# A change to a kernel

A Trainium2 kernel in Tile. Each change is traced through the code before it is run; then its result is given, and at the end why.

## The inputs

From the reference program:

~~~python
D_MODEL = 1024
BATCH = 1
SEQ = 256
DEPTH = 2
HEAD_DIM = 64
A_Q_HEADS = 6
A_KV_HEADS = 2
WINDOW = 128
B_HEADS = 6
MOBA_BLOCK = 256
MOBA_TOPK = 3
MOBA_Q_CHUNK = 64
C_HEADS = 12
FOX_Q_BLOCK = 128
MEM_HEADS = 4
MEM_LEN = 256
EVEN_MIX = (A_Q_HEADS + B_HEADS + MEM_HEADS) * HEAD_DIM
ODD_MIX = (C_HEADS + MEM_HEADS) * HEAD_DIM
EVEN_SPLIT = [A_Q_HEADS * HEAD_DIM, A_KV_HEADS * HEAD_DIM, A_KV_HEADS * HEAD_DIM,
              B_HEADS * HEAD_DIM, B_HEADS * HEAD_DIM, B_HEADS * HEAD_DIM,
              MEM_HEADS * HEAD_DIM, EVEN_MIX]
ODD_SPLIT = [C_HEADS * HEAD_DIM, C_HEADS * HEAD_DIM, C_HEADS * HEAD_DIM, C_HEADS,
             MEM_HEADS * HEAD_DIM, ODD_MIX]
EVEN_IN = sum(EVEN_SPLIT)
ODD_IN = sum(ODD_SPLIT)
N_ALIBI = A_Q_HEADS + B_HEADS
EPS = 1e-6
NEG = -1e30
SCALE = HEAD_DIM ** -0.5
kernel_name = 'hybrid_swa_moba_fox_memory_trunk'
_drawn_inputs = setup_inputs
def setup_inputs(seed: int = 0) -> dict:
    key = jax.random.key(seed)
    ks = jax.random.split(key, 18)
    NE = (DEPTH + 1) // 2
    NO = DEPTH // 2
    D = D_MODEL
    f32 = jnp.float32
    def w(k, shape, fan_in):
        return jax.random.normal(k, shape, f32) * fan_in ** -0.5
    def gain(k, shape):
        return 1.0 + 0.02 * jax.random.normal(k, shape, f32)
    return {
        'x': jax.random.normal(ks[0], (BATCH, SEQ, D), f32),
        'mem': jax.random.normal(ks[1], (BATCH, MEM_LEN, D), f32),
        'e_norm': gain(ks[2], (NE, D)),
        'e_w_in': w(ks[3], (NE, D, EVEN_IN), D),
        'e_qk_norm': gain(ks[4], (NE, 6, HEAD_DIM)),
        'e_sinks': 0.5 * jax.random.normal(ks[5], (NE, A_Q_HEADS), f32),
        'e_mem_norm': gain(ks[6], (NE, D)),
        'e_w_mem_kv': w(ks[7], (NE, D, 2 * MEM_HEADS * HEAD_DIM), D),
        'e_w_out': w(ks[8], (NE, EVEN_MIX, D), EVEN_MIX),
        'o_norm': gain(ks[9], (NO, D)),
        'o_w_in': w(ks[10], (NO, D, ODD_IN), D),
        'o_qk_norm': gain(ks[11], (NO, 4, HEAD_DIM)),
        'o_b_f': jax.random.uniform(ks[12], (NO, C_HEADS), f32, 1.0, 3.0),
        'o_mem_norm': gain(ks[13], (NO, D)),
        'o_w_mem_kv': w(ks[14], (NO, D, 2 * MEM_HEADS * HEAD_DIM), D),
        'o_w_out': w(ks[15], (NO, ODD_MIX, D), ODD_MIX),
    }
def setup_inputs(seed=0):
    import zlib
    import numpy as np
    out = dict(_drawn_inputs(seed))
    spreads = {}
    factors = {'e_norm': 8.0,
     'e_qk_norm': 8.0,
     'e_sinks': 59.08,
     'e_mem_norm': 8.0,
     'o_norm': 7.442,
     'o_qk_norm': 8.0,
     'o_mem_norm': 8.0}
    for name, (base, spread) in spreads.items():
        noise = np.random.default_rng([zlib.crc32(name.encode()), seed]).standard_normal(out[name].shape)
        drawn = base * np.exp(spread * noise) if base else spread * noise
        out[name] = __import__('jax').numpy.asarray(drawn.astype(out[name].dtype))
    for name, factor in factors.items():
        out[name] = (out[name] * factor).astype(out[name].dtype)
    return out
~~~

## The kernel

This version passes the check below.

~~~python
import math
from contextlib import ExitStack
import concourse.bass as bass
import concourse.tile as tile
from concourse import mybir
from concourse.masks import make_identity
from concourse._compat import with_exitstack
F32 = mybir.dt.float32
F32R = mybir.dt.float32r
AF = mybir.ActivationFunctionType
ALU = mybir.AluOpType
AX = mybir.AxisListType
PSUM = bass.MemoryType.PSUM
P = 128
D = 1024
HD = 64
EPS = 1e-6
BIG = 1e30
NKT = D // P
PIECE_KT = 2
NPIECE = NKT // PIECE_KT
W_BUFS = 4
HOIST = 400
PT_BUFS = 3
SQ_BUFS = 2
POST = 0
U_BUFS = {1: 4, 2: 6}
KL_BUFS = {1: 2, 2: 3}
FAST = ("z1", "mem1")
RAW_BUFS = 3
SLOPES = [2.0 ** (-8.0 * h / 12.0) for h in range(1, 13)]
class Chunk:
    def __init__(self, name, act, srcs, post, order=None, perm=False):
        self.name, self.act, self.srcs, self.post = name, act, srcs, post
        self.n = sum(s[2] for s in srcs)
        self.kts = order or [(2 * i, 2 * i + 1) for i in range(NPIECE)]
        self.perm = perm
        self.acc = None
@with_exitstack
def tile_hybrid_trunk(
    ctx: ExitStack,
    tc: tile.TileContext,
    x, mem, e_norm, e_w_in, e_qk_norm, e_sinks, e_mem_norm, e_w_mem_kv, e_w_out,
    o_norm, o_w_in, o_qk_norm, o_b_f, o_mem_norm, o_w_mem_kv, o_w_out, out,
):
    nc = tc.nc
    x, mem, out = x[0], mem[0], out[0]
    e_w_in, e_w_mem_kv, e_w_out = e_w_in[0], e_w_mem_kv[0], e_w_out[0]
    o_w_in, o_w_mem_kv, o_w_out = o_w_in[0], o_w_mem_kv[0], o_w_out[0]
    const = ctx.enter_context(tc.tile_pool(name="const", bufs=1))
    big = ctx.enter_context(tc.tile_pool(name="big", bufs=1))
    wp = ctx.enter_context(tc.tile_pool(name="wp", bufs=W_BUFS))
    qkp = ctx.enter_context(tc.tile_pool(name="qkp", bufs=2))
    wk = ctx.enter_context(tc.tile_pool(name="wk", bufs=2))
    st = ctx.enter_context(tc.tile_pool(name="st", bufs=3))
    ps_acc = ctx.enter_context(tc.tile_pool(name="ps_acc", bufs=2, space=PSUM))
    ps_at = ctx.enter_context(tc.tile_pool(name="ps_at", bufs=4, space=PSUM))
    nc.scalar.preload_act_table_set("natural_log_exp_and_others")
    ident = const.tile([P, P], F32, name="ident")
    make_identity(nc, ident)
    xt = big.tile([P, 2, D], F32, tag="x", name="xt")
    memt = big.tile([P, 2, D], F32, tag="zm", name="memt")
    rows_a = const.tile([P, P], F32, name="rows_a")
    rows_b = const.tile([P, P], F32, name="rows_b")
    nc.vector.memset(rows_a, 0.0)
    nc.scalar.dma_start(rows_a[0:8, :], e_norm[0].rearrange("(k p) -> k p", p=P))
    nc.vector.memset(rows_b, 0.0)
    sink = const.tile([P, 6], F32, name="sink")
    bfc = const.tile([P, 12], F32, name="bfc")
    warm = wk.tile([P, 512], F32, tag="p", name="warm", bufs=4)
    nc.vector.memset(warm, 0.0)
    def small_loads():
        for half in range(2):
            nc.gpsimd.dma_start(rows_b[0:6, half * HD:(half + 1) * HD], e_qk_norm[0])
            nc.gpsimd.dma_start(rows_b[6:10, half * HD:(half + 1) * HD], o_qk_norm[0])
        for j, v in enumerate((e_mem_norm, o_norm, o_mem_norm)):
            nc.gpsimd.dma_start(rows_b[10 + 8 * j:18 + 8 * j, :],
                                v[0].rearrange("(k p) -> k p", p=P))
        nc.gpsimd.dma_start(sink, e_sinks[0:1, :].broadcast_to([P, 6]))
        nc.gpsimd.dma_start(bfc, o_b_f[0:1, :].broadcast_to([P, 12]))
    def newconst(shape, name, value):
        tl = const.tile(shape, F32, name=name)
        nc.gpsimd.memset(tl, value)
        return tl
    ones_c = newconst([P, 1], "ones_c", 1.0)
    cs_aq = const.tile([P, 8], F32, name="cs_aq")
    cs_bq = const.tile([P, 6], F32, name="cs_bq")
    for h in range(6):
        nc.gpsimd.memset(cs_aq[:, h:h + 1], SLOPES[h] ** 2 / HD)
        nc.gpsimd.memset(cs_bq[:, h:h + 1], SLOPES[6 + h] ** 2 / HD)
    nc.gpsimd.memset(cs_aq[:, 6:8], 1.0 / HD)
    cs_one = newconst([P, 8], "cs_one", 1.0 / HD)
    gcol = const.tile([P, 34], F32, name="gcol")
    gn0 = const.tile([P, 8], F32, name="gn0")
    gq = const.tile([P, 10], F32, name="gq")
    mask_b = const.tile([P, 384], F32, name="mask_b")
    mask_a = const.tile([P, 384], F32, name="mask_a")
    mask_c = const.tile([P, 384], F32, name="mask_c")
    tri = const.tile([P, P], F32, name="tri")
    ones = const.tile([P, P], F32, name="ones")
    esel = const.tile([P, 12], F32R, name="esel")
    def causal(tl, fill):
        nc.gpsimd.affine_select(tl[:, 0:128], tl[:, 0:128], pattern=[[-1, 128]],
                                compare_op=ALU.is_ge, fill=fill, base=0, channel_multiplier=1)
        nc.gpsimd.affine_select(tl[:, 128:384], tl[:, 128:384], pattern=[[-1, 256]],
                                compare_op=ALU.is_ge, fill=fill, base=128, channel_multiplier=1)
    def build_consts():
        di = wk.tile([P, 384], mybir.dt.int32, tag="sq", bufs=SQ_BUFS, name="di")
        nc.gpsimd.iota(di[:, 0:128], pattern=[[-1, 128]], base=0, channel_multiplier=1)
        nc.gpsimd.iota(di[:, 128:384], pattern=[[-1, 256]], base=128, channel_multiplier=1)
        nc.gpsimd.tensor_copy(mask_b, di)
        causal(mask_b, BIG)
        nc.gpsimd.tensor_copy(mask_a, mask_b)
        nc.gpsimd.affine_select(mask_a[:, 128:384], mask_a[:, 128:384], pattern=[[1, 256]],
                                compare_op=ALU.is_gt, fill=BIG, base=0, channel_multiplier=-1)
        nc.gpsimd.memset(mask_c, 0.0)
        causal(mask_c, BIG)
        nc.gpsimd.memset(ones, 1.0)
        nc.gpsimd.affine_select(tri, ones, pattern=[[1, P]], compare_op=ALU.is_ge,
                                fill=0.0, base=0, channel_multiplier=-1)
        es = wk.tile([P, 4, 12], F32, tag="sq", bufs=SQ_BUFS, name="es")
        for j in range(4):
            nc.gpsimd.memset(es[:, j, :], 1.0)
            nc.gpsimd.affine_select(es[:, j, :], es[:, j, :], pattern=[[1, 12]],
                                    compare_op=ALU.is_equal, fill=0.0, base=32 * j,
                                    channel_multiplier=-1)
        esf = wk.tile([P, 12], F32, tag="ob", name="esf")
        nc.vector.tensor_reduce(esf, es.rearrange("p j h -> p h j"), axis=AX.X, op=ALU.add)
        nc.vector.tensor_copy(esel, esf)
    def build_gains(rows, dst):
        g_ps = ps_at.tile([P, 512], F32, tag="at", name="g_ps")
        nc.tensor.transpose(g_ps[:, 0:P], rows, ident)
        nc.vector.tensor_copy(dst, g_ps[:, 0:dst.shape[-1]])
    T = {}
    def rsqrt_(v, n, name):
        y = st.tile([P, n], F32, tag="rs_y", name=f"y_{name}")
        t = st.tile([P, n], F32, tag="rs_t", name=f"t_{name}")
        nc.scalar.activation(y, v, AF.Ln)
        nc.scalar.activation(y, y, AF.Exp, scale=-0.5)
        nc.vector.tensor_mul(t, y, y)
        nc.vector.scalar_tensor_tensor(t, t, -0.5, v, op0=ALU.mult, op1=ALU.mult)
        r = st.tile([P, n], F32, tag="rs_r", name=f"r_{name}")
        nc.vector.scalar_tensor_tensor(r, t, 1.5, y, op0=ALU.add, op1=ALU.mult)
        return r
    class Rms:
        def __init__(self, src, name):
            ss = st.tile([P, 2], F32, tag="ss1", name=f"ss_{name}")
            for t in range(2):
                junk = wk.tile([P, D], F32, tag="sq", bufs=SQ_BUFS, name=f"sq_{name}_{t}")
                nc.scalar.activation(junk, src[:, t, :], AF.Square, accum_out=ss[:, t:t + 1])
            self.finish(ss, name)
        def finish(self, ss, name):
            v = st.tile([P, 2], F32, tag="v1", name=f"v_{name}")
            nc.vector.tensor_scalar(v, ss, 1.0 / D, EPS, op0=ALU.mult, op1=ALU.add)
            self.ev = const.tile([P, 2], F32, name=f"ev_{name}")
            nc.vector.tensor_scalar_mul(self.ev, v, HD * EPS)
            y = rsqrt_(v, 2, name)
            self.r = const.tile([P, 2], F32, name=f"r_{name}")
            nc.vector.tensor_copy(self.r, y)
            self.nr = const.tile([P, 2], F32, name=f"nr_{name}")
            nc.vector.tensor_scalar_mul(self.nr, y, -1.0)
    def split_from(hi, lo, src):
        nc.scalar.copy(hi, src)
        nc.vector.tensor_sub(lo, src, hi.bitcast(F32))
    def pair_tiles(tag, name):
        return (big.tile([P, NKT, 256], F32R, tag=tag + "h", name=name + "_hi"),
                big.tile([P, NKT, 256], F32R, tag=tag + "l", name=name + "_lo"))
    def gain_split(hT, items):
        for k, src, g in items:
            hi = nc.scalar.activation(hT[0][:, k, :], src, AF.Copy, scale=g)
        for k, src, g in items:
            nc.vector.scalar_tensor_tensor(hT[1][:, k, :], src, g, hT[0][:, k, :].bitcast(F32),
                                           op0=ALU.mult, op1=ALU.subtract)
        return hi
    def turn(src, k0, name):
        tp = ps_at.tile([P, 2, 256], F32, tag="at", name=f"tp_{name}_{k0}")
        for t in range(2):
            for j in range(2):
                nc.tensor.transpose(tp[:, j, t * P:(t + 1) * P],
                                    src[:, t, (k0 + j) * P:(k0 + j + 1) * P], ident)
        return tp
    def turn_x0(hT, t, k0):
        tp = ps_at.tile([P, 4, P], F32, tag="at", name=f"tp_x0_{t}_{k0}")
        for j in range(4):
            nc.tensor.transpose(tp[:, j, :], xt[:, t, (k0 + j) * P:(k0 + j + 1) * P], ident)
        tt = slice(t * P, (t + 1) * P)
        return gain_split([y[:, :, tt] for y in hT],
                          [(k0 + j, tp[:, j, :], gn0[:, k0 + j:k0 + j + 1]) for j in range(4)])
    def turn_x1(hT, k0):
        tp = turn(xt, k0, "x1")
        return gain_split(hT, [(k0 + j, tp[:, j, :], gcol[:, 18 + k0 + j:19 + k0 + j])
                               for j in range(2)])
    pieces = []
    def add_chunk(c):
        for i in range(NPIECE):
            pieces.append((c, i))
    state = {"dma": 0, "prep": 0}
    raws, preps = {}, {}
    def emit_dma(i):
        c, p = pieces[i]
        k0, k1 = c.kts[p]
        raw = wp.tile([P, PIECE_KT, 512], F32, tag="raw", name=f"raw_{c.name}_{p}", bufs=RAW_BUFS)
        raws[i] = raw
        at = 0
        for w, c0, n in c.srcs:
            cols, to = slice(c0, c0 + n), slice(at, at + n)
            at += n
            if c.perm and k0 == 0:
                for hf in range(2):
                    nc.sync.dma_start(
                        raw[hf * HD:(hf + 1) * HD, :, to],
                        w[hf * 192:hf * 192 + 128, cols].rearrange("(k p) c -> p k c", p=HD))
            elif c.perm and k0 == 2:
                for hf in range(2):
                    nc.sync.dma_start(raw[hf * HD:(hf + 1) * HD, 0, to],
                                      w[hf * 192 + 128:hf * 192 + 192, cols])
                nc.sync.dma_start(raw[:, 1, to], w[3 * P:4 * P, cols])
            else:
                nc.sync.dma_start(raw[:, :, to],
                                  w[k0 * P:(k1 + 1) * P, cols].rearrange("(k p) c -> p k c", p=P))
    def emit_prep(i):
        c, p = pieces[i]
        raw = raws.pop(i)
        hi = wp.tile([P, PIECE_KT, 512], F32R, tag="whi", name=f"whi_{c.name}_{p}")
        lo = wp.tile([P, PIECE_KT, 512], F32R, tag="wlo", name=f"wlo_{c.name}_{p}")
        nc.scalar.copy(hi[:, :, :c.n], raw[:, :, :c.n])
        nc.vector.tensor_sub(lo[:, :, :c.n], raw[:, :, :c.n], hi[:, :, :c.n].bitcast(F32))
        preps[i] = (hi, lo)
    def advance(i):
        n = len(pieces)
        while state["dma"] < min(n, i + W_BUFS + RAW_BUFS - 1) and \
                state["dma"] < state["prep"] + RAW_BUFS:
            emit_dma(state["dma"])
            state["dma"] += 1
        while state["prep"] < min(n, i + W_BUFS):
            emit_prep(state["prep"])
            state["prep"] += 1
            if state["dma"] < n and state["dma"] < state["prep"] + RAW_BUFS:
                emit_dma(state["dma"])
                state["dma"] += 1
    def emit_mm(i):
        c, p = pieces[i]
        hi, lo = preps.pop(i)
        aT = c.act()
        if p == 0:
            c.acc = ps_acc.tile([P, 2, 512], F32, tag="acc", name=f"acc_{c.name}")
        ks = range(c.kts[p][0], c.kts[p][1] + 1)
        steps = [(j, k, t) for j, k in enumerate(ks) for t in range(2)]
        if p in (0, NPIECE - 1):
            steps.sort(key=lambda x: x[2])
        for j, k, t in steps:
            a_hi = aT[0][:, k, t * P:(t + 1) * P]
            a_lo = aT[1][:, k, t * P:(t + 1) * P]
            o = c.acc[:, t, :c.n]
            first = p == 0 and j == 0
            last = p == NPIECE - 1 and j == PIECE_KT - 1
            nc.tensor.matmul(o, a_hi, hi[:, j, :c.n], start=first, stop=False)
            nc.tensor.matmul(o, a_hi, lo[:, j, :c.n], start=False, stop=False)
            nc.tensor.matmul(o, a_lo, hi[:, j, :c.n], start=False, stop=last)
        if p == NPIECE - 1:
            with tc.high_priority(offset=POST):
                c.post(c.acc)
    def qk_post(acc, c0, n, cs, rms, name, blocks, perm_a=False, mid=None):
        w = n * HD
        sq = wk.tile([P, 2, 512], F32, tag="sq", bufs=SQ_BUFS, name=f"qsq_{name}")
        nc.scalar.activation(sq[:, :, :w], acc[:, :, c0:c0 + w], AF.Square)
        if mid:
            mid()
        ss = st.tile([P, 2, n], F32, tag="ss", name=f"qss_{name}")
        nc.vector.tensor_reduce(ss, sq[:, :, :w].rearrange("p t (h d) -> p t h d", d=HD),
                                axis=AX.X, op=ALU.add)
        v = st.tile([P, 2 * n], F32, tag="vv", name=f"qv_{name}")
        for t in range(2):
            nc.vector.scalar_tensor_tensor(v[:, t * n:(t + 1) * n], ss[:, t, :],
                                           rms.ev[:, t:t + 1], cs[:, :n],
                                           op0=ALU.add, op1=ALU.mult)
        r = rsqrt_(v, 2 * n, name)
        qn = wk.tile([P, 2, 512], F32, tag="sq", bufs=SQ_BUFS, name=f"qn_{name}")
        r3 = r.rearrange("p (t h) -> p t h", t=2)
        for t in range(2):
            rb = r3[:, t, :, None].broadcast_to([P, n, HD])
            src = acc[:, t, c0:c0 + w].rearrange("p (h d) -> p h d", d=HD)
            if perm_a:
                dst = qn[:, t, 0:384].rearrange("p (i f d) -> p f i d", f=2, d=HD)
                for f in range(2):
                    nc.vector.tensor_mul(dst[:, f], src[:, 3 * f:3 * f + 3, :],
                                         rb[:, 3 * f:3 * f + 3, :])
                nc.vector.tensor_mul(qn[:, t, 384:512].rearrange("p (h d) -> p h d", d=HD),
                                     src[:, 6:8, :], rb[:, 6:8, :])
            else:
                nc.vector.tensor_mul(qn[:, t, :w].rearrange("p (h d) -> p h d", d=HD), src, rb)
        b0 = 0
        for kind, key, nb, gain in blocks:
            for g in range(0, nb, 2):
                m = min(2, nb - g)
                tp = ps_at.tile([P, 2, 256], F32, tag="at", name=f"qt_{name}_{b0}_{g}")
                for j in range(m):
                    for t in range(2):
                        b = b0 + g + j
                        nc.tensor.transpose(tp[:, j, t * P:(t + 1) * P],
                                            qn[:, t, b * P:(b + 1) * P], ident)
                (q_parts if kind == "q" else k_parts)(key, g, tp, m, gain)
            b0 += nb
    HALF = (slice(0, HD), slice(HD, P))
    def q_parts(key, b, tp, m, gain):
        u = qkp.tile([P, 2, m, 256], F32R, tag=f"u{m}", name=f"u_{key}{b}", bufs=U_BUFS[m])
        for f in range(2):
            own = HALF[f]
            nc.scalar.activation(u[own, f], tp[own, :m, :], AF.Copy, scale=gain[own])
        for f in range(2):
            own, other = HALF[f], HALF[1 - f]
            nc.vector.scalar_tensor_tensor(u[other, f], tp[own, :m, :], gain[own],
                                           u[own, f].bitcast(F32),
                                           op0=ALU.mult, op1=ALU.subtract)
        for j in range(m):
            T[key, b + j] = (u, j)
    def k_parts(key, b, tp, m, gain):
        u = qkp.tile([P, 2, m, 256], F32R, tag=f"u{m}", name=f"u_{key}{b}", bufs=U_BUFS[m])
        lo = qkp.tile([P, m, 256], F32R, tag=f"kl{m}", name=f"kl_{key}{b}", bufs=KL_BUFS[m])
        for f in range(2):
            for half in HALF:
                nc.scalar.activation(u[half, f], tp[HALF[f], :m, :], AF.Copy, scale=gain[HALF[f]])
        for f in range(2):
            own = HALF[f]
            nc.vector.scalar_tensor_tensor(lo[own], tp[own, :m, :], gain[own],
                                           u[own, f].bitcast(F32),
                                           op0=ALU.mult, op1=ALU.subtract)
        for j in range(m):
            T[key, b + j] = (u, lo, j)
    def v_post(acc, c0, n, rms, dst):
        for t in range(2):
            nc.vector.tensor_scalar_mul(dst[:, t, :], acc[:, t, c0:c0 + n], rms.r[:, t:t + 1])
    def silu_post(acc, rms, zs):
        s = wk.tile([P, 2, 512], F32, tag="sq", bufs=SQ_BUFS, name="sg")
        for t in range(2):
            nc.scalar.activation(s[:, t, :], acc[:, t, :], AF.Exp, scale=rms.nr[:, t:t + 1])
        nc.scalar.activation(s, s, AF.Ln, bias=ones_c)
        nc.scalar.activation(s, s, AF.Exp, scale=-1.0)
        for t in range(2):
            nc.vector.scalar_tensor_tensor(zs[:, t, :], acc[:, t, :], rms.r[:, t:t + 1],
                                           s[:, t, :], op0=ALU.mult, op1=ALU.mult)
    units = []
    pend = []
    def pump(n=1):
        while n > 0 and units:
            ready, fn = units[0]
            if not ready():
                return
            units.pop(0)
            fn()
            n -= 1
    def add_pair(pr):
        units.append((pr.s_ready, pr.scores))
        if pend:
            pv = pend.pop()
            units.append((pv.s_ready, pv.transp))
            units.append((pv.v_ready, pv.values))
        pend.append(pr)
    def end_pairs():
        while pend:
            pv = pend.pop()
            units.append((pv.s_ready, pv.transp))
            units.append((pv.v_ready, pv.values))
    class Pair:
        def __init__(self, name, kind, q, k, v, heads, layer, kt_out, v_ready, zsel, vcols):
            self.name, self.kind = name, kind
            self.q, self.k, self.v = q, k, v
            self.heads, self.layer, self.kt_out = heads, layer, kt_out
            self.zsel, self.vcols = zsel, vcols
            self.s_ready = lambda: True
            self.v_ready = v_ready
        def scores(self):
            nm = st.tile([P, 2, 2], F32, tag="nm", name=f"nm_{self.name}")
            sums = st.tile([P, 2, 2], F32, tag="sums", name=f"sum_{self.name}")
            self.sums = sums
            self.p = []
            (uq, jq), (uk, lk, jk) = T[self.q], T[self.k]
            full = self.kind == "m"
            edges = [(0, 256), (256, 512)] if full else [(0, 128), (128, 384)]
            for f in range(2):
                h = self.heads[f]
                rr = HALF[f]
                s = ps_at.tile([P, 512], F32, tag="at", name=f"s_{self.name}_{f}")
                for t in range(2):
                    o, tt = s[:, 256 * t:256 * t + 256], slice(t * P, (t + 1) * P)
                    nc.tensor.matmul(o, uq[:, f, jq, tt], uk[:, f, jk, :], start=True, stop=False)
                    nc.tensor.matmul(o, uq[rr, f, jq, tt], lk[rr, jk, :], start=False,
                                     stop=self.kind != "c")
                    if self.kind == "c":
                        nc.tensor.matmul(o, esel[rr, h:h + 1].broadcast_to([HD, P]),
                                         T["ct"][rr, :], start=False, stop=True)
                pt = wk.tile([P, 512], F32, tag="p", name=f"p_{self.name}_{f}", bufs=4)
                self.p.append(pt)
                if full:
                    nc.vector.tensor_reduce(nm[:, f, :], s.rearrange("p (t k) -> p t k", t=2),
                                            axis=AX.X, op=ALU.min)
                    src = s
                else:
                    mask = {"a": mask_a, "b": mask_b, "c": mask_c}[self.kind]
                    scale = {"a": SLOPES[h], "b": SLOPES[6 + h] if h < 6 else 0.0,
                             "c": 1.0}[self.kind]
                    init = negsink[:, h:h + 1] if self.kind == "a" else 3.0e38
                    for t, (a, b) in enumerate(edges):
                        nc.vector.tensor_tensor_reduce(
                            out=pt[:, a:b], in0=s[:, 256 * t:256 * t + b - a], in1=mask[:, a:b],
                            scale=scale, scalar=init, op0=ALU.add, op1=ALU.min,
                            accum_out=nm[:, f, t:t + 1])
                    src = pt
                for t, (a, b) in enumerate(edges):
                    nc.scalar.activation(pt[:, a:b], src[:, a:b], AF.Exp, scale=-1.0,
                                         bias=nm[:, f, t:t + 1], accum_out=sums[:, f, t:t + 1])
            if self.kind == "a":
                es = st.tile([P, 2, 2], F32, tag="es", name=f"es_{self.name}")
                for f in range(2):
                    h = self.heads[f]
                    nc.vector.tensor_scalar_add(es[:, f, :], nm[:, f, :], sink[:, h:h + 1])
                nc.scalar.activation(es, es, AF.Exp)
                nc.vector.tensor_add(sums, sums, es)
        def transp(self):
            self.pT = []
            full = self.kind == "m"
            order = [0, 2, 1, 3] if full else [0, 1, 2]
            w = P * len(order)
            for f in range(2):
                tp = ps_at.tile([P, 512], F32, tag="at", name=f"tp_{self.name}_{f}")
                for j, b in enumerate(order):
                    nc.tensor.transpose(tp[:, j * P:(j + 1) * P],
                                        self.p[f][:, b * P:(b + 1) * P], ident)
                pT = wk.tile([P, 512], F32, tag="pT", name=f"pT_{self.name}_{f}", bufs=PT_BUFS)
                nc.scalar.copy(pT[:, :w], tp[:, :w])
                self.pT.append(pT)
        def values(self):
            full = self.kind == "m"
            rec = st.tile([P, 2, 2], F32, tag="rec", name=f"rec_{self.name}")
            nc.vector.reciprocal(rec, self.sums)
            o = ps_at.tile([P, 2, 256], F32, tag="at", name=f"o_{self.name}")
            v = self.v()
            for kt in range(2):
                q0 = 0 if (full or kt == 0) else P
                for f in range(2):
                    c = self.vcols[f]
                    nc.tensor.matmul(o[f * HD:(f + 1) * HD, 0, q0:256], v[:, kt, c:c + HD],
                                     self.pT[f][:, 256 * kt:256 * kt + 256 - q0],
                                     start=kt == 0, stop=kt == 1)
            zs = wk.tile([P, 2, P], F32, tag="zs", name=f"zs_{self.name}")
            zsil = zsils[self.layer]
            for t in range(2):
                nc.gpsimd.tensor_mul(
                    zs[:, t, :].rearrange("p (f d) -> p f d", d=HD), self.zsel(zsil, t),
                    rec[:, :, t:t + 1].broadcast_to([P, 2, HD]))
            for t in range(2):
                nc.tensor.transpose(o[:, 1, t * P:(t + 1) * P], zs[:, t, :], ident)
            ob = wk.tile([P, 256], F32, tag="ob", name=f"ob_{self.name}")
            nc.scalar.copy(ob, o[:, 0, :])
            nc.vector.tensor_mul(ob, ob, o[:, 1, :])
            yT = yTs[self.layer]
            split_from(yT[0][:, self.kt_out, :], yT[1][:, self.kt_out, :], ob)
            done.add(f"o{self.layer}_{self.kt_out}")
    negsink = const.tile([P, 6], F32, name="negsink")
    zsils, yTs, R, hTs, hms = {}, {}, {}, {}, {}
    done = set()
    def pairs_cols(c):
        return lambda z, t: z[:, t, c:c + P].rearrange("p (f d) -> p f d", d=HD)
    def post_ch0(acc):
        qk_post(acc, 0, 8, cs_aq, R[0], "ch0",
                [("q", "aq", 3, gq[:, 0:1]), ("k", "ak", 1, gcol[:, 1:2])], perm_a=True)
        for i in range(3):
            add_pair(Pair(f"a{i}", "a", ("aq", i), ("ak", 0), lambda: T["av"], (i, i + 3), 0, i,
                          lambda: "z0" in done and "ch1" in done,
                          lambda z, t, i=i: z[:, t, 0:384].rearrange(
                              "p (f j d) -> p f j d", f=2, d=HD)[:, :, i, :],
                          (0, HD)))
    def post_ch1(acc):
        T["av"] = qkp.tile([P, 2, 128], F32, tag="av", name="av", bufs=1)
        qk_post(acc, 128, 6, cs_bq, R[0], "ch1", [("q", "bq", 3, gq[:, 2:3])],
                mid=lambda: v_post(acc, 0, 128, R[0], T["av"]))
        done.add("ch1")
    def post_ch2(acc):
        T["bv"] = qkp.tile([P, 2, 384], F32, tag="v4", name="bv", bufs=1)
        qk_post(acc, 0, 6, cs_one, R[0], "ch2", [("k", "bk", 3, gcol[:, 3:4])],
                mid=lambda: v_post(acc, 384, 128, R[0], T["bv"][:, :, 0:128]))
        for i in range(3):
            add_pair(Pair(f"b{i}", "b", ("bq", i), ("bk", i), lambda: T["bv"],
                          (2 * i, 2 * i + 1), 0, 3 + i,
                          lambda i=i: "ch3" in done and ("z0" if i < 1 else "z1") in done,
                          pairs_cols(384 + P * i), (P * i, P * i + HD)))
    def post_ch3(acc):
        qk_post(acc, 256, 4, cs_one, R[0], "ch3", [("q", "mq0", 2, gq[:, 4:5])],
                mid=lambda: v_post(acc, 0, 256, R[0], T["bv"][:, :, 128:384]))
        done.add("ch3")
        add_mem_pairs(0, lambda: "z1" in done)
        end_pairs()
    def add_mem_pairs(layer, ready):
        for i in range(2):
            add_pair(Pair(f"m{layer}{i}", "m", (f"mq{layer}", i), (f"mk{layer}", i),
                          lambda: T[f"mv{layer}"], (2 * i, 2 * i + 1), layer, 6 + i, ready,
                          pairs_cols(768 + P * i), (P * i, P * i + HD)))
    def post_memkv(layer, grow):
        def f(acc):
            T[f"mv{layer}"] = qkp.tile([P, 2, 256], F32, tag="mv", name=f"mv{layer}", bufs=3)
            qk_post(acc, 0, 4, cs_one, R["m"], f"mem{layer}",
                    [("k", f"mk{layer}", 2, gcol[:, grow:grow + 1])],
                    mid=lambda: v_post(acc, 256, 256, R["m"], T[f"mv{layer}"]))
        return f
    def post_z(layer, half):
        def f(acc):
            if layer not in zsils:
                zsils[layer] = big.tile([P, 2, D], F32, tag="zm", name=f"z{layer}")
                yTs[layer] = pair_tiles("TC", f"yT{layer}")
            silu_post(acc, R[layer], zsils[layer][:, :, 512 * half:512 * half + 512])
            done.add(f"z{half}" if layer == 0 else f"y{half}")
        return f
    def post_out(layer, half):
        def f(acc):
            dst = xt[:, :, 512 * half:512 * half + 512]
            if layer == 1:
                for t in range(2):
                    o = wk.tile([P, 512], F32, tag="p", name=f"o_{half}_{t}", bufs=4)
                    nc.vector.tensor_add(o, acc[:, t, :], dst[:, t, :])
                    nc.sync.dma_start(out[t * P:(t + 1) * P, 512 * half:512 * half + 512], o)
                return
            if half == 0:
                hTs[1] = pair_tiles("TA", "hT1")
                T["ss1"] = const.tile([P, 2, 2], F32, name="ss_x1")
            with tc.high_priority(offset=HOIST):
                for j in range(2):
                    cc = slice(256 * j, 256 * j + 256)
                    nc.vector.tensor_add(dst[:, :, cc], acc[:, :, cc], dst[:, :, cc])
                    hi = turn_x1(hTs[1], 4 * half + 2 * j)
                with tc.issue_after(hi.ins):
                    for t in range(2):
                        junk = wk.tile([P, 512], F32, tag="p", name=f"sq_x1_{half}_{t}", bufs=4)
                        nc.scalar.activation(junk, dst[:, t, :], AF.Square,
                                             accum_out=T["ss1"][:, half, t:t + 1])
                if half == 1:
                    ss = st.tile([P, 2], F32, tag="ss1", name="ss_x1s")
                    nc.vector.tensor_add(ss, T["ss1"][:, 0, :], T["ss1"][:, 1, :])
                    R[1] = Rms.__new__(Rms)
                    R[1].finish(ss, "x1")
        return f
    def post_cfmq(acc):
        xf = st.tile([P, 2, 12], F32, tag="f1", name="xf")
        for t in range(2):
            nc.vector.scalar_tensor_tensor(xf[:, t, :], acc[:, t, 0:12], R[1].r[:, t:t + 1], bfc,
                                           op0=ALU.mult, op1=ALU.add)
        qk_post(acc, 12, 4, cs_one, R[1], "cfmq", [("q", "mq1", 2, gq[:, 8:9])])
        add_mem_pairs(1, lambda: "y1" in done)
        a = st.tile([P, 2, 12], F32, tag="f2", name="fa")
        nc.vector.scalar_tensor_tensor(a, xf, -1.0, xf, op0=ALU.mult, op1=ALU.max)
        e = st.tile([P, 2, 12], F32, tag="f3", name="fe")
        nc.scalar.activation(e, a, AF.Exp, scale=-1.0)
        u = st.tile([P, 2, 12], F32, tag="f4", name="fu")
        nc.vector.tensor_scalar_add(u, e, 1.0)
        ln = st.tile([P, 2, 12], F32, tag="f5", name="fl")
        nc.scalar.activation(ln, u, AF.Ln)
        ru = st.tile([P, 2, 12], F32, tag="f6", name="fr")
        nc.vector.reciprocal(ru, u)
        nc.vector.scalar_tensor_tensor(u, u, -1.0, e, op0=ALU.add, op1=ALU.subtract)
        nc.vector.tensor_mul(u, u, ru)
        nc.vector.tensor_sub(u, u, ln)
        lf = wk.tile([P, 2, P], F32, tag="ob", name="lf")
        nc.vector.memset(lf, 0.0)
        nc.vector.scalar_tensor_tensor(lf[:, :, 0:12], xf, 0.0, u, op0=ALU.min, op1=ALU.add)
        for j in range(1, 4):
            nc.vector.tensor_copy(lf[:, :, 32 * j:32 * j + 12], lf[:, :, 0:12])
        cp = ps_at.tile([P, 512], F32, tag="at", name="cT_ps")
        nc.tensor.matmul(cp[:, 0:128], lf[:, 0, :], tri, start=True, stop=True)
        nc.tensor.matmul(cp[:, 128:256], lf[:, 0, :], ones, start=True, stop=False)
        nc.tensor.matmul(cp[:, 128:256], lf[:, 1, :], tri, start=False, stop=True)
        ct = const.tile([P, 256], F32R, name="ct")
        chi = const.tile([P, 256], F32R, name="chi")
        nc.scalar.copy(chi, cp[:, 0:256])
        for j in range(4):
            jj = slice(32 * j, 32 * j + 32)
            if j % 2 == 0:
                nc.scalar.copy(ct[jj, :], cp[jj, 0:256])
            else:
                nc.vector.tensor_sub(ct[jj, :], cp[jj, 0:256], chi[jj, :].bitcast(F32))
        T["ct"] = ct
    def add_fox(j, q, k, v, blk):
        add_pair(Pair(f"c{j}", "c", (q, blk), (k, blk), v, (2 * j, 2 * j + 1), 1, j,
                      lambda: ("va" if j >= 4 else "vb") in done and f"y{j // 4}" in done,
                      pairs_cols(P * j), (P * blk, P * blk + HD)))
    def post_qka(acc):
        qk_post(acc, 0, 8, cs_one, R[1], "qka",
                [("q", "qa", 2, gq[:, 6:7]), ("k", "ka", 2, gcol[:, 7:8])])
        for j in (4, 5):
            add_fox(j, "qa", "ka", lambda: T["va"], j - 4)
    def post_va(acc):
        T["va"] = qkp.tile([P, 2, 256], F32, tag="mv", name="va", bufs=3)
        v_post(acc, 0, 256, R[1], T["va"])
        done.add("va")
    def post_qb(acc):
        qk_post(acc, 0, 8, cs_one, R[1], "qb", [("q", "qb", 4, gq[:, 6:7])])
    def post_kb(acc):
        qk_post(acc, 0, 8, cs_one, R[1], "kb", [("k", "kb", 4, gcol[:, 7:8])])
        for j in range(4):
            add_fox(j, "qb", "kb", lambda: T["vb"], j)
        end_pairs()
    def post_vb(acc):
        T["vb"] = qkp.tile([P, 2, 512], F32, tag="v4", name="vb", bufs=1)
        v_post(acc, 0, 512, R[1], T["vb"])
        done.add("vb")
    def h(layer):
        return lambda: hTs[layer]
    def hm(layer):
        return lambda: hms[layer]
    for name, src, post in (
            ("ch0", (e_w_in, 0, 512), post_ch0),
            ("mem0", (e_w_mem_kv, 0, 512), post_memkv(0, 5)), ("ch1", (e_w_in, 512, 512), post_ch1),
            ("z0", (e_w_in, 2048, 512), post_z(0, 0)), ("ch2", (e_w_in, 1024, 512), post_ch2),
            ("ch3", (e_w_in, 1536, 512), post_ch3),
            ("z1", (e_w_in, 2560, 512), post_z(0, 1)),
            ("mem1", (o_w_mem_kv, 0, 512), post_memkv(1, 9))):
        act = hm(int(name[3])) if name.startswith("mem") else h(0)
        add_chunk(Chunk(name, act, [src], post))
    for c in range(2):
        add_chunk(Chunk(f"out0{c}", lambda: yTs[0], [(e_w_out, 512 * c, 512)], post_out(0, c),
                        perm=True))
    for name, srcs, post in (
            ("cfmq", [(o_w_in, 2304, 268)], post_cfmq),
            ("y1", [(o_w_in, 2572 + 512, 512)], post_z(1, 1)),
            ("va", [(o_w_in, 2048, 256)], post_va),
            ("qka", [(o_w_in, 512, 256), (o_w_in, 1280, 256)], post_qka),
            ("qb", [(o_w_in, 0, 512)], post_qb),
            ("kb", [(o_w_in, 768, 512)], post_kb),
            ("vb", [(o_w_in, 1536, 512)], post_vb),
            ("y0", [(o_w_in, 2572, 512)], post_z(1, 0))):
        add_chunk(Chunk(name, h(1), srcs, post))
    fin = [Chunk(f"out1{c}", lambda: yTs[1], [(o_w_out, 512 * c, 512)], post_out(1, c),
                 order=[(6, 7), (4, 5), (0, 1), (2, 3)]) for c in range(2)]
    for i in range(NPIECE):
        for c in range(2):
            pieces.append((fin[c], i))
    nc.sync.dma_start(xt[:, 0, :], x[0:P, :])
    emit_dma(0)
    nc.sync.dma_start(xt[:, 1, :], x[P:2 * P, :])
    for i in range(1, RAW_BUFS):
        emit_dma(i)
    state["dma"] = RAW_BUFS
    wps = ps_at.tile([P, 512], F32, tag="at", name="wps")
    for i in range(2):
        nc.tensor.matmul(wps, warm[:, 0:P], warm, start=True, stop=True)
    build_gains(rows_a, gn0)
    hTs[0] = pair_tiles("TA", "hT0")
    for t in range(2):
        for k0 in (0, 4):
            hi0 = turn_x0(hTs[0], t, k0)
    memT = big.tile([P, NKT, 256], F32, tag="memT", name="memT")
    def build_memT():
        for k0 in range(0, NKT, 2):
            tp = turn(memt, k0, "m")
            nc.scalar.copy(memT[:, k0:k0 + 2, :], tp)
        R["m"] = Rms(memt, "m")
    def build_hm(layer):
        hms[layer] = pair_tiles("TB", f"hmT{layer}")
        gain_split(hms[layer], [(k, memT[:, k, :], gcol[:, 10 + 16 * layer + k:11 + 16 * layer + k])
                                for k in range(NKT)])
    for i in range(len(pieces)):
        c, p = pieces[i]
        advance(i)
        if i == 0:
            with tc.issue_after(hi0.ins):
                R[0] = Rms(xt, "x0")
            small_loads()
            build_gains(rows_b, gcol)
            nc.vector.tensor_scalar_mul(gq, gcol[:, 0:10], -(HD ** -0.5))
            nc.vector.tensor_scalar_mul(negsink, sink, -1.0)
            build_consts()
        if i == 0:
            for t in range(2):
                nc.sync.dma_start(memt[:, t, :], mem[t * P:(t + 1) * P, :])
            build_memT()
            build_hm(0)
        if c.name == "z1" and p == 2:
            build_hm(1)
        if c.name.startswith("out"):
            need = [f"o{c.name[3]}_{k}" for k in c.kts[p]]
            while not all(n in done for n in need):
                before = len(units)
                pump(1)
                assert len(units) < before
        emit_mm(i)
        pump(2 if c.name in FAST else 1)
_INS = ['x', 'mem', 'e_norm', 'e_w_in', 'e_qk_norm', 'e_sinks', 'e_mem_norm', 'e_w_mem_kv',
        'e_w_out', 'o_norm', 'o_w_in', 'o_qk_norm', 'o_b_f', 'o_mem_norm', 'o_w_mem_kv',
        'o_w_out']
_OUTS = [((1, 256, 1024), 'float32')]
def kernel(**inputs):
    import numpy as _np
    import concourse.bacc as _bacc
    import concourse.tile as _tile
    from concourse import mybir as _mybir
    from concourse.bass_utils import run_bass_kernel_spmd as _run
    nc = _bacc.Bacc("TRN2", target_bir_lowering=False, num_devices=1)
    arrays, args = {}, []
    for name in _INS:
        a = _np.ascontiguousarray(inputs[name])
        arrays[f"in_{name}_dram"] = a
        args.append(nc.dram_tensor(f"in_{name}_dram", a.shape, _mybir.dt.from_np(a.dtype),
                                   kind="ExternalInput").ap())
    for i, (shape, dtype) in enumerate(_OUTS):
        dt = _mybir.dt.from_np(_np.dtype(dtype))
        args.append(nc.dram_tensor(f"out_{i}_dram", shape, dt, kind="ExternalOutput").ap())
    with _tile.TileContext(nc, schedule_with_timeline_sim=True) as tc:
        tile_hybrid_trunk(tc, *args)
    r = _run(nc, [arrays], core_ids=[0])
    return r.results[0]["out_0_dram"]
~~~

## The check

Each version is built for the chip and then run in the instruction-level simulator with its race detector on. The run must end, and the outputs must be finite and agree with the reference within bounds. A version can fail by a data race, a semaphore race, a deadlock, NaN or inf, wrong values, a read of memory that it has not written, or a refusal by the build. The simulator fills memory that was never written with NaN and refuses most reads of bytes that still belong to an earlier tile. Tile gives a tile its slot at its first write; tiles of one tag take their slots in the order in which the code first writes them, while other ready work may be reordered; a deadlock over slots is found when the kernel is built. The race detector takes semaphore waits and drains, with what follows from them, as order. Queue order serves between TensorE's matmuls and transposes, except in the row-tile case below; on another engine it does not order a compute instruction's write after an earlier compute instruction's read, whatever the distance. It also counts as data races, when nothing orders them, two engines on one PSUM bank and 32-partition quadrant, reads included; two matmuls from different row tiles of one tiling mode into one bank and quadrant; and two Pool instructions in which different Q7 cores both read or both write the same 16 partitions, the cores being counted from each operand's start partition. A wait on an engine's compute instruction covers its earlier compute instructions. Most reads of SBUF or PSUM bytes last written under another tensor's name are refused, padding included.

## Change 1, to the kernel above

~~~diff
--- before.py
+++ after.py
@@ -26,7 +26,7 @@
 POST = 0
 U_BUFS = {1: 4, 2: 6}
 KL_BUFS = {1: 2, 2: 3}
-FAST = ("z1", "mem1")
+BACKLOG = 3
 RAW_BUFS = 3
 SLOPES = [2.0 ** (-8.0 * h / 12.0) for h in range(1, 13)]
 class Chunk:
@@ -331,14 +331,13 @@
         for t in range(2):
             nc.vector.tensor_scalar_mul(dst[:, t, :], acc[:, t, c0:c0 + n], rms.r[:, t:t + 1])
     def silu_post(acc, rms, zs):
+        for t in range(2):
+            nc.vector.tensor_scalar_mul(zs[:, t, :], acc[:, t, :], rms.r[:, t:t + 1])
         s = wk.tile([P, 2, 512], F32, tag="sq", bufs=SQ_BUFS, name="sg")
-        for t in range(2):
-            nc.scalar.activation(s[:, t, :], acc[:, t, :], AF.Exp, scale=rms.nr[:, t:t + 1])
+        nc.scalar.activation(s, zs, AF.Exp, scale=-1.0)
         nc.scalar.activation(s, s, AF.Ln, bias=ones_c)
         nc.scalar.activation(s, s, AF.Exp, scale=-1.0)
-        for t in range(2):
-            nc.vector.scalar_tensor_tensor(zs[:, t, :], acc[:, t, :], rms.r[:, t:t + 1],
-                                           s[:, t, :], op0=ALU.mult, op1=ALU.mult)
+        nc.vector.tensor_mul(zs, zs, s)
     units = []
     pend = []
     def pump(n=1):
@@ -606,10 +605,10 @@
     def hm(layer):
         return lambda: hms[layer]
     for name, src, post in (
-            ("ch0", (e_w_in, 0, 512), post_ch0),
-            ("mem0", (e_w_mem_kv, 0, 512), post_memkv(0, 5)), ("ch1", (e_w_in, 512, 512), post_ch1),
-            ("z0", (e_w_in, 2048, 512), post_z(0, 0)), ("ch2", (e_w_in, 1024, 512), post_ch2),
-            ("ch3", (e_w_in, 1536, 512), post_ch3),
+            ("z0", (e_w_in, 2048, 512), post_z(0, 0)), ("ch0", (e_w_in, 0, 512), post_ch0),
+            ("ch1", (e_w_in, 512, 512), post_ch1),
+            ("mem0", (e_w_mem_kv, 0, 512), post_memkv(0, 5)),
+            ("ch2", (e_w_in, 1024, 512), post_ch2), ("ch3", (e_w_in, 1536, 512), post_ch3),
             ("z1", (e_w_in, 2560, 512), post_z(0, 1)),
             ("mem1", (o_w_mem_kv, 0, 512), post_memkv(1, 9))):
         act = hm(int(name[3])) if name.startswith("mem") else h(0)
@@ -667,10 +666,12 @@
             nc.vector.tensor_scalar_mul(gq, gcol[:, 0:10], -(HD ** -0.5))
             nc.vector.tensor_scalar_mul(negsink, sink, -1.0)
             build_consts()
-        if i == 0:
+        if i == 1:
             for t in range(2):
                 nc.sync.dma_start(memt[:, t, :], mem[t * P:(t + 1) * P, :])
+        if i == 4:
             build_memT()
+        if i == 8:
             build_hm(0)
         if c.name == "z1" and p == 2:
             build_hm(1)
@@ -681,7 +682,7 @@
                 pump(1)
                 assert len(units) < before
         emit_mm(i)
-        pump(2 if c.name in FAST else 1)
+        pump(2 if len(units) > BACKLOG else 1)
 _INS = ['x', 'mem', 'e_norm', 'e_w_in', 'e_qk_norm', 'e_sinks', 'e_mem_norm', 'e_w_mem_kv',
         'e_w_out', 'o_norm', 'o_w_in', 'o_qk_norm', 'o_b_f', 'o_mem_norm', 'o_w_mem_kv',
         'o_w_out']
~~~

### Trace

1. The hunks, in order.
- Constants: `FAST` goes and `BACKLOG = 3` arrives.
- `silu_post`: `zs` is now written first by two `tensor_scalar_mul`. `s` (pool `wk`, tag `"sq"`, 2 buffers) is then written by one Exp that reads `zs`, and `zs` is multiplied by `s` in place.
- Chunk list: `z0` moves to the front and `mem0` moves behind `ch1`.
- Main loop: the two `memt` DMAs move to `i == 1`, `build_memT()` to `i == 4`, `build_hm(0)` to `i == 8`. They touch tag `"zm"` (pool `big`, 1 buffer), tag `"at"`, tag `"sq"`, and `memT`.
- Pump: the count depends on `len(units) > BACKLOG`.

2. Pieces by index. With NPIECE = 4, `z0` is 0..3, `ch0` 4..7, `ch1` 8..11, `mem0` 12..15, `ch2` 16..19, `ch3` 20..23, `z1` 24..27, `mem1` 28..31. `hms[0]` is assigned at i = 8, and `emit_mm(12)` is the first call of `c.act()` that needs it. `R["m"]` is assigned at i = 4 and used in `post_memkv` at i = 15. In Python terms every name exists before use.

3. Operands of the new `silu_post`. `nc.vector.tensor_scalar_mul(zs[:, t, :], acc[:, t, :], rms.r[:, t:t + 1])` reads PSUM as its one tensor input and a [P, 1] scalar from SBUF, and writes SBUF: legal. `nc.scalar.activation(s, zs, AF.Exp, scale=-1.0)` covers [P, 2, 512] on both sides. Here `zs` is `zsils[layer][:, :, 512 * half:512 * half + 512]`, two runs of 512. The product `zs * s` equals a·r·sigmoid(a·r), since `s` becomes exp(-ln(1+exp(-z))). The old value is kept. `rms.nr` is simply unused.

4. Is `R[0]` there for `z0`? At i = 0 the line `R[0] = Rms(xt, "x0")` runs before `emit_mm(0)`, and the post runs at i = 3. Its `junk` tiles take `"sq"` slots first, then `di` and `es` in `build_consts`. All of these read `xt` or constants only, so they finish and release. No trouble there.

5. Tag `"zm"`, one slot. `memt = big.tile([P, 2, D], F32, tag="zm", name="memt")` and `zsils[layer] = big.tile([P, 2, D], F32, tag="zm", name=f"z{layer}")` share it. First writes in code order: `memt` by the DMA at i = 1, then `z0` by the `tensor_scalar_mul` in `post_z(0, 0)` at i = 3. So `memt` holds the slot, and `z0` gets it only once every access of `memt` is done. Those accesses are the transposes in `turn(memt, k0, "m")` and the Squares in `R["m"] = Rms(memt, "m")`, both emitted at i = 4, after the write that waits for them.

6. Does that alone stop the build? Tile may reorder other ready work, so the i = 4 readers can be taken before the waiting write of `z0`, provided nothing they need lies behind that write. The question is therefore which slots these readers require.

7. The transposes need `"at"` slots. Ahead of them in that tag are `wps`, `g_ps` and the `tp_x0` tiles. All are written and read without `zsils[0]`. They can also be evacuated to `memT`, whose tag `"memT"` is its own. Four buffers rotate, so these four turns proceed. That half closes: the transposed reads of `memt` can be done early.

8. The Squares are different. In `Rms.__init__`, `junk = wk.tile([P, D], F32, tag="sq", bufs=SQ_BUFS, name=f"sq_{name}_{t}")` is first written by `nc.scalar.activation(junk, src[:, t, :], AF.Square, ...)`. The `"sq"` first writes run in code order: `sq_x0_0`, `sq_x0_1`, `di`, `es`, then `sg` (from `post_z(0, 0)`, i = 3), then `sq_m_0`, `sq_m_1` (i = 4). So `sq_m_0` cannot take its first write until `sg` has taken its own, even though there are two slots and both may be free.

9. What does the first write of `sg` need? It is `nc.scalar.activation(s, zs, AF.Exp, scale=-1.0)`, which reads `zs`, hence both `tensor_scalar_mul` writes into `zsils[0]`. Those need the `"zm"` slot, hence the release of `memt`.

10. Following the chain by hand: write of `z0` waits for release of `memt`. Release of `memt` waits for the Square into `sq_m_0` (and `sq_m_1`). That Square waits for the first write of `sg`, by the order of tag `"sq"`. That write waits for the write of `z0`. The chain closes on itself. Reordering other work cannot break it, because each link is either a data dependence or an order within one tag.

11. Would the former body of `silu_post` have carried the same chain? There `s` was first written by an Exp that read `acc` and `rms.nr`, and `zs` only came in the last instruction. `sg` could then take its slot before `zsils[0]` existed. One more look at the second slot: `sg` would hold one `"sq"` buffer and the junk tiles would pass through the other. So the link from `sg` to `zs` is new with this diff, and it joins the new position of `build_memT()` to make the cycle.

12. Could `memt` have released earlier, or could `z0` come first in tag `"zm"`? The DMA loop runs under `if i == 1`, two iterations before the post at i = 3, so `memt` is first in the tag. Its release depends on all accessors, the i = 4 ones included. Neither escape exists.

13. The remaining places. Tag `u2` (6 buffers) receives aq, bq, mk0, bk, mq0, mk1, six tiles. `u1` (4 buffers) receives aq2, ak, bq2, bk2. The changed order of `mem0` and `ch1` swaps entries but keeps the counts. The pump rule changes only when units are emitted; their sequence still comes from `add_pair`, and the guards `ready()` stay. The later `zm` tile, `z1` of layer 1, is written at chunk `y1`, after all layer-0 pairs have been pumped. None of this fails before the cycle.

14. Forecast: on every schedule the scheduler should run out of ready work with `z0`'s first write, the Squares over `memt` and `sg`'s first write waiting on one another. This slot deadlock would be found when the kernel is built, ahead of any numeric comparison.

Verdict before the run: it deadlocks (chance of passing: 3 in 100).

### Result

The version deadlocked.

~~~text
DeadlockException: Deadlock detected!
Tile z0_357 (needed by I-360, InstTensorScalarPtr from kernel.py::335) is waiting for a slot of tag 'zm' of pool 'big' (bufs=1); all of that tag's slots are held by memt_86.
Tile hmT1_hi_1313 (needed by I-1315, InstActivation from kernel.py::170) is waiting for a slot of tag 'TBh' of pool 'big' (bufs=1); all of that tag's slots are held by hmT0_hi_596.
Tile acc_ch1_614 (needed by I-615, InstMatmult from kernel.py::257) is waiting for a slot of tag 'acc' of pool 'ps_acc' (bufs=2); all of that tag's slots are held by acc_ch0_418, acc_z0_288.
Tile whi_mem0_0_639 (needed by I-641, InstTensorCopy from kernel.py::226) is waiting for a slot of tag 'whi' of pool 'wp' (bufs=4); all of that tag's slots are held by whi_ch1_0_431, whi_ch1_1_449, whi_ch1_2_467, whi_ch1_3_590.
Tile raw_mem0_3_643 (needed by I-644, InstDMACopy from kernel.py::219) is waiting for a slot of tag 'raw' of pool 'wp' (bufs=3); all of that tag's slots are held by raw_mem0_0_453, raw_mem0_1_471, raw_mem0_2_594.
If the tiles on a line above must be live at the same time, raise bufs= for their tag or give some of them another tag.
  line 706, in kernel: with _tile.TileContext(nc, schedule_with_timeline_sim=True) as tc:
~~~

## Trying a fix

Step 10 already has this fault: z0_357, needed by I-360 at line 335, waits for the one "zm" slot that memt_86 holds. The other lines are likely knock-on. The repair needs memt's Squares ahead of `sg` in "sq"; only the index of `build_memT()` must move.

~~~diff
--- before.py
+++ after.py
@@ -670,5 +670,5 @@
             for t in range(2):
                 nc.sync.dma_start(memt[:, t, :], mem[t * P:(t + 1) * P, :])
-        if i == 4:
+        if i == 3:
             build_memT()
         if i == 8:
~~~

At i = 3 `build_memT()` runs before `emit_mm(3)` and its post, so `sq_m_0` and `sq_m_1` precede `sg` in tag "sq". The Squares and turns then need nothing behind z0's first write, and memt releases. The new `silu_post` and chunk order stay. Recounted, "u2" holds six tiles before `cfmq` and "kl2" three. The remaining risk is a second fault hidden so far, perhaps in the changed pumping; that seems small. Chance of passing: 90 in 100.

The patched version passed the check.

The pass bears out step 10's cycle, and the check found no second fault; the patched version was not run on a chip. The patch cures the fault and gives up one iteration of the delay to `build_memT()`. "The repair needs memt's Squares ahead of `sg`" and "only the index of `build_memT()` must move" are too strong: first writing `s` from `acc` again would also break the cycle. "Likely knock-on" was a guess, borne out by the pass.

## Why change 1 failed

The deciding rule is in the check's text: tiles of one tag are first written in code order, so a free slot does not let a later tile pass an earlier one. Before the change the Squares over `memt` stood at `i == 0`, ahead of every post, and `s` was first written from `acc`, so nothing that `memt` needed for its release waited for `zsils[0]`.

On a chip. The build stops while the instructions are being ordered, so no program exists and nothing reaches a chip.

The trace in hindsight. The forecast was right. Steps 8 to 10 decided it, and step 11 correctly shows that both the moved `build_memT()` and the new body of `silu_post` are needed for the cycle.

Step 13 is false in "six tiles" for `u2`: six covers layer 0 and `mem1` only. Adding `mq1`, `qa`, `ka`, two of `qb` and two of `kb` gives 13. Step 7's "written and read" does not hold for `wps`, which nothing reads; its slot is released after the two matmuls that write it, so the step's conclusion stands.

The deadlock message shows that memt's slot was never released, and `hmT0_hi_596` in a slot fits the transposes getting through, as step 7 said. The `"sq"` order is not printed in it; the patched version, which changes only where `build_memT()` stands and so puts the Squares ahead of `sg`, passed and bears it out.

To carry over. When readers of a tile stand in the code behind the first write of the later tile that needs its slot, check whether those readers need a slot of another tag in which an earlier tile's first write depends, directly or through other instructions, on that later tile. Moving the readers or adding such a dependence can each close the cycle.
